# A change to a kernel

A Trainium2 kernel in Tile for eight cores. Each change is traced through the code before it is run; then its result is given, and at the end why.

## The inputs

From the reference program:

~~~python
D_MODEL = 1024
BATCH = 1
SEQ = 1024
DEPTH = 1
CHUNK = 64
Q_BLOCK = 128
SB_HEADS = 8
SB_HEAD_DIM = 64
SB_WIDTH = SB_HEADS * SB_HEAD_DIM
HG_HEADS = 4
HG_HEAD_DIM = 128
HG_WIDTH = HG_HEADS * HG_HEAD_DIM
N_BRANCHES = 2
IN_COLS = 3 * SB_WIDTH + 4 * HG_WIDTH + N_BRANCHES * D_MODEL
N_EXPERTS = 64
TOP_K = 8
N_GROUPS = 8
TOPK_GROUPS = 4
EXPERT_DIM = 256
SHARED_DIM = 256
ROUTED_SCALE = 2.5
DISPATCH_BLOCK = 256
N_MOD = 6
EPS = 1e-6
kernel_name = 'chunk_causal_sb_hgrn2_moe_block'
_drawn_inputs = setup_float32
def setup_float32(seed: int = 0) -> dict:
    key = jax.random.key(0)
    ks = jax.random.split(key, 22)
    f32 = jnp.float32
    L, D = DEPTH, D_MODEL
    def nrm(k, shape, scale):
        return jax.random.normal(k, shape, f32) * scale
    return {
        'x': nrm(ks[0], (BATCH, SEQ, D), 1.0),
        'c': nrm(ks[1], (BATCH, D), 1.0),
        'w_ada': nrm(ks[2], (L, D, N_MOD * D), 0.5 * D ** -0.5),
        'b_ada': nrm(ks[3], (L, N_MOD * D), 0.02),
        'norm1_g': 1.0 + nrm(ks[4], (L, D), 0.02),
        'w_in': nrm(ks[5], (L, D, IN_COLS), D ** -0.5),
        'sb_q_norm_g': 1.0 + nrm(ks[6], (L, SB_HEAD_DIM), 0.02),
        'sb_k_norm_g': 1.0 + nrm(ks[7], (L, SB_HEAD_DIM), 0.02),
        'hg_lb_logits': nrm(ks[8], (DEPTH + 1, HG_WIDTH), 0.1),
        'hg_norm_g': 1.0 + nrm(ks[9], (L, HG_HEAD_DIM), 0.02),
        'w_branch_sb': nrm(ks[10], (L, SB_WIDTH, D), SB_WIDTH ** -0.5),
        'w_branch_hg': nrm(ks[11], (L, HG_WIDTH, D), HG_WIDTH ** -0.5),
        'w_out': nrm(ks[12], (L, D, D), D ** -0.5),
        'norm2_g': 1.0 + nrm(ks[13], (L, D), 0.02),
        'w_router': nrm(ks[14], (L, D, N_EXPERTS), D ** -0.5),
        'router_bias': nrm(ks[15], (L, N_EXPERTS), 0.01),
        'w_e_gate': nrm(ks[16], (L, N_EXPERTS, D, EXPERT_DIM), D ** -0.5),
        'w_e_up': nrm(ks[17], (L, N_EXPERTS, D, EXPERT_DIM), D ** -0.5),
        'w_e_down': nrm(ks[18], (L, N_EXPERTS, EXPERT_DIM, D), EXPERT_DIM ** -0.5),
        'w_s_gate': nrm(ks[19], (L, D, SHARED_DIM), D ** -0.5),
        'w_s_up': nrm(ks[20], (L, D, SHARED_DIM), D ** -0.5),
        'w_s_down': nrm(ks[21], (L, SHARED_DIM, D), SHARED_DIM ** -0.5),
    }
def setup_float32(seed=0):
    import zlib
    import numpy as np
    out = dict(_drawn_inputs(seed))
    spreads = {}
    factors = {'norm1_g': 4.263,
     'sb_q_norm_g': 23.255,
     'sb_k_norm_g': 25.587,
     'hg_lb_logits': 7.787,
     'hg_norm_g': 6.083,
     'norm2_g': 7.397,
     'router_bias': 5.227}
    for name, (base, spread) in spreads.items():
        noise = np.random.default_rng([zlib.crc32(name.encode()), seed]).standard_normal(out[name].shape)
        drawn = base * np.exp(spread * noise) if base else spread * noise
        out[name] = __import__('jax').numpy.asarray(drawn.astype(out[name].dtype))
    for name, factor in factors.items():
        out[name] = (out[name] * factor).astype(out[name].dtype)
    return out
def setup_inputs():
    return {k: jnp.asarray(v).astype(jnp.bfloat16) for k, v in setup_float32(0).items()}
~~~

## The kernel

This version passes the check below. Parts that the changes do not touch are left out, as marked.

~~~python
import concourse.bass as bass
from concourse import mybir
F32 = mybir.dt.float32
BF = mybir.dt.bfloat16
F16 = mybir.dt.float16
AF = mybir.ActivationFunctionType
OP = mybir.AluOpType
AX = mybir.AxisListType
I32 = mybir.dt.int32
NB = 18
ALL = ("core_a", "core_b", "hbm")
GRP = [list(range(8))]
# ... lines 13 to 20 left out
def kernel(tc, ins, outs):
    nc = tc.nc
    V, S, G, T, Y = nc.vector, nc.scalar, nc.gpsimd, nc.tensor, nc.sync
# ... lines 24 to 28 left out
    with es:
        cst = es.enter_context(tc.sbuf_pool(name="cst", bufs=1))
        sm = cst.tile([30, 128], BF, name="sm")
        Y.dma_start(out=sm[0:8, :], in_=ins["c"][0, :].rearrange("(k p) -> k p", p=128))
        Y.dma_start(out=sm[8:16, :], in_=ins["norm1_g"][0, :].rearrange("(k p) -> k p", p=128))
        Y.dma_start(out=sm[16:24, :], in_=ins["norm2_g"][0, :].rearrange("(k p) -> k p", p=128))
        Y.dma_start(out=sm[24:30, :], in_=ins["b_ada"][0, :].rearrange("(k p) -> k p", p=128))
        idb = cst.tile([128, 128], BF, name="idb")
        idf = cst.tile([128, 128], F32, name="idf")
        onesf = cst.tile([128, 128], F32, name="onesf")
        G.memset(onesf[:], 1.0)
        G.affine_select(out=idf[:], in_=onesf[:], pattern=[[-1, 128]], compare_op=OP.is_equal, fill=0.0, base=0, channel_multiplier=1)
        G.tensor_copy(idb[:], idf[:])
        mh = cst.tile([128, 16], F32, name="mh")
        G.memset(mh[:], -0.5)
        h2d = nc.dram_tensor("h2d", [1152, 1024], BF)
        accd = nc.dram_tensor("accd", [1152, 1024], BF)
        A1 = cst.tile([128, 8], F32, name="A1")
        A2 = cst.tile([128, 8], F32, name="A2")
        modall = cst.tile([128, 8, 6], F32, name="modall")
        mv = modall[:].rearrange("p r j -> p (r j)")
# ... lines 50 to 53 left out
        sgn = cst.tile([128, 512], F32, name="sgn")
        sgm = cst.tile([128, 2048], F32, name="sgm")
        xo = cst.tile([128, 1024], BF, name="xo")
        x1 = cst.tile([128, 1024], F32, name="x1")
        g2B = cst.tile([128, 1024], F32, name="g2B")
        h2T = cst.tile([128, 2, 8, 128], BF, name="h2T")
# ... lines 60 to 63 left out
        R1 = esM.enter_context(tc.sbuf_pool(name="R1", bufs=1, side="right"))
        wb = R1.tile([128, 8, 1024], BF, name="wb")
        wo = R1.tile([128, 8, 1024], BF, name="wo")
        wr = R1.tile([128, 8, 64], BF, name="wr")
        rbias = R1.tile([128, 64], BF, name="rbias")
        ngb = R1.tile([128, 128], BF, name="ngb")
        g1B = R1.tile([128, 1024], F32, name="g1B")
        A2B = R1.tile([128, 1024], F32, name="A2B")
        s2B = R1.tile([128, 1024], F32, name="s2B")
        esP = es.enter_context(contextlib.ExitStack())
        ps = esP.enter_context(tc.psum_pool(name="ps", bufs=2))
        def bank(nm, tag, bufs=2):
            return ps.tile([128, 512], F32, name=nm, tag=tag, bufs=bufs)
        def bankT(nm):
# ... lines 78 to 85 stand in the diff
        hqT = A0.tile([128, 1024], F32, name="hqT")
        lbc = A0.tile([128, 2], F32, name="lbc")
        bT = A0.tile([128, 2], F32, name="bT")
        ggb = A0.tile([128, 2, 64], BF, name="ggb")
        lrow = A0.tile([2, 128], BF, name="lrow")
        tmp = A0.tile([128, 1024], F32, name="tmp")
        fg = A0.tile([128, 1024], F32, name="fg")
        gc = A0.tile([128, 16, 64], F32, name="gc")
        ge = A0.tile([128, 16, 64], F32, name="ge")
        rst = A0.tile([128, 16, 64], BF, name="rst")
        eref = A0.tile([128, 16], F32, name="eref")
        elst = A0.tile([128, 16], F32, name="elst")
# ... lines 98 to 117 stand in the diff
                Y.dma_start(out=xa[:, t, :], in_=x[0, t * 128:(t + 1) * 128, :])
            w_in = ins["w_in"][0]
            hd = pid // 2
            for j, col in enumerate((hd * 128 + 1536, hd * 128 + 2560)):
                Y.dma_start(out=wt[:, :, j * 128:(j + 1) * 128], in_=w_in[:, bass.ds(col, 128)].rearrange("(k p) c -> p k c", p=128))
            for j, col in enumerate((pid * 64, pid * 64 + 512, pid * 64 + 2048, pid * 64 + 1024)):
                Y.dma_start(out=wn[:, :, j * 64:(j + 1) * 64], in_=w_in[:, bass.ds(col, 64)].rearrange("(k p) c -> p k c", p=128))
            Y.dma_start(out=xo[:], in_=x[0, bass.ds(pid * 128, 128), :])
            Y.dma_start(out=lrow[:], in_=ins["hg_lb_logits"][:, bass.ds(hd * 128, 128)])
            Y.dma_start(out=ggb[:, 0, :], in_=ins["sb_q_norm_g"][0:1, :].to_broadcast([128, 64]))
            Y.dma_start(out=ggb[:, 1, :], in_=ins["sb_k_norm_g"][0:1, :].to_broadcast([128, 64]))
            Y.dma_start(out=ngb[:], in_=ins["hg_norm_g"][0:1, :].to_broadcast([128, 128]))
            Y.dma_start(out=wb[:, 0:4, :], in_=ins["w_branch_sb"][0].rearrange("(k p) c -> p k c", p=128))
            Y.dma_start(out=wb[:, 4:8, :], in_=ins["w_branch_hg"][0].rearrange("(k p) c -> p k c", p=128))
            for h in range(2):
                Y.dma_start(out=wo[:, h * 4:h * 4 + 4, :], in_=ins["w_out"][0, h * 512:h * 512 + 512, :].rearrange("(k p) c -> p k c", p=128))
            with tc.manual_schedule(engines={mybir.EngineType.PE, mybir.EngineType.Activation, mybir.EngineType.DVE}):
                smf = u1.tile([30, 128], F32, name="smf")
                G.tensor_copy(smf[:], sm[:])
                pt = bank("pt", "g", 1)
                T.transpose(pt[:, 0:30], smf[:], idf[0:30, 0:30])
                S.copy(smT[:, 0:30], pt[:, 0:30])
                cs = u1.tile([128, 8], F32, name="cs")
                csh = u1.tile([128, 8, 2], BF, name="csh")
                S.activation(cs[:], smT[:, 0:8], AF.Sigmoid)
# ... lines 143 to 145 left out
                pm = bank("pm", "o", 1)
                for j in range(6):
                    for k in range(8):
                        for h in range(2):
                            T.matmul(pm[:, j:j + 1], lhsT=wada[:, k, j * 128:(j + 1) * 128], rhs=csh[:, k, h:h + 1], start=(k == 0 and h == 0), stop=(k == 7 and h == 1))
                mmine = u1.tile([128, 6], F32, name="mmine")
                V.tensor_add(mmine[:], pm[:, 0:6], smT[:, 24:30])
                with tc.collective(replica_groups=GRP, shared_outs=[modall[:]], sems=1) as cc:
                    n = cc.remote_dma_broadcast_einops(modall[:], mmine[:], remote_sem=cc.sems[0], repeat="R p f -> S p R f")
                    cc.wait_inc(cc.sems[0], n, acquire=[modall[:]])
                ss = u1.tile([128, 8], F32, name="ss")
                for t in range(8):
                    pT = bankT("pT")
                    for k in range(8):
# ... lines 160 to 168 stand in the diff
            V.tensor_copy(rhl1[:, 0, :], r1[:])
            V.tensor_sub(rhl1[:, 1, :], r1[:], rhl1[:, 0, :])
            for c in range(2):
                prb = bank("prb", "z")
                for t in range(4):
                    for h in range(2):
                        T.matmul(prb[:, t * 128:(t + 1) * 128], lhsT=rhl1[:, h, c * 4 + t:c * 4 + t + 1].to_broadcast([128, 128]), rhs=idb[:], start=h == 0, stop=h == 1)
                S.copy(rB[:, c * 512:(c + 1) * 512], prb[:])
            V.tensor_scalar(A1[:], mv[:, 8:16], 1.0, None, OP.add)
            V.tensor_mul(A1[:], A1[:], smT[:, 8:16])
            sh1_hl = u1.tile([128, 8, 2], BF, name="sh1_hl")
            V.tensor_copy(sh1_hl[:, :, 0], mv[:, 0:8])
            V.tensor_sub(sh1_hl[:, :, 1], mv[:, 0:8], sh1_hl[:, :, 0])
            for k in range(8):
                S.activation(wt16[:, k, :], wt[:, k, :], AF.Copy, scale=A1[:, k:k + 1])
                V.tensor_scalar(wh[:, k, :], wn[:, k, :], A1[:, k:k + 1], None, OP.mult)
                V.scalar_tensor_tensor(wl[:, k, :], in0=wn[:, k, :], scalar=A1[:, k:k + 1], in1=wh[:, k, :], op0=OP.mult, op1=OP.subtract)
            lrf = u1.tile([2, 128], F32, name="lrf")
            V.tensor_copy(lrf[:], lrow[:])
            pl = bank("pl", "h")
            T.transpose(pl[:, 0:2], lrf[:], idf[0:2, 0:2])
            ld = u1.tile([128, 1], F32, name="ld")
            ll = u1.tile([128, 2], F32, name="ll")
            V.tensor_copy(ll[:], pl[:, 0:2])
            V.tensor_sub(ld[:], ll[:, 0:1], ll[:, 1:2])
            S.activation(lbc[:, 0:1], ld[:], AF.Sigmoid)
            V.tensor_scalar(lbc[:, 1:2], lbc[:, 0:1], -1.0, 1.0, OP.mult, OP.add)
            pb2 = bank("pb2", "o", 1)
            pb2v = pb2[:, 0:4].rearrange("p (m h) -> p m h", h=2)
            for m in range(2):
                for k in range(8):
                    T.matmul(pb2v[:, m, :], lhsT=wt[:, k, m * 128:(m + 1) * 128], rhs=sh1_hl[:, k, :], start=k == 0, stop=k == 7)
# ... lines 201 to 206 stand in the diff
                    for k in range(8):
                        T.matmul(pf[:], lhsT=wt16[:, k, m * 128:(m + 1) * 128], rhs=xT[:, k, c * 512:(c + 1) * 512], start=k == 0, stop=k == 7)
                    V.tensor_mul(dst[:, c * 512:(c + 1) * 512], pf[:], rB[:, c * 512:(c + 1) * 512])
            gef = ge[:].rearrange("p a b -> p (a b)")
            S.activation(fT[:], fT[:], AF.Sigmoid, bias=bT[:, 0:1])
            S.activation(fg[:], fT[:], AF.Identity, scale=lbc[:, 1:2], bias=lbc[:, 0:1])
            S.activation(tmp[:], hqT[:], AF.Sigmoid, bias=bT[:, 1:2])
            V.scalar_tensor_tensor(hqT[:], in0=hqT[:], scalar=bT[:, 1:2], in1=tmp[:], op0=OP.add, op1=OP.mult)
            V.tensor_scalar(fT[:], fg[:], -1.0, 1.0, OP.mult, OP.add)
            S.activation(fg[:], fg[:], AF.Ln)
            V.tensor_tensor_scan(gc[:].rearrange("p a b -> p (a b)"), rst[:].rearrange("p a b -> p (a b)"), fg[:], 0.0, OP.mult, OP.add)
            V.tensor_sub(ge[:], gc[:], gc[:, :, 31:32].to_broadcast([128, 16, 64]))
            S.activation(tmp[:], gef, AF.Exp)
            S.activation(fg[:], gef, AF.Exp, scale=-1.0)
            qe, ke = hqT, fT
            V.tensor_mul(qe[:], hqT[:], tmp[:])
            V.tensor_mul(ke[:], fT[:], fg[:])
            S.activation(eref[:], gc[:, :, 31], AF.Exp)
            S.activation(elst[:], gc[:, :, 63], AF.Exp)
            S.activation(edf[:], ge[:, :, 63], AF.Exp)
            pb = bank("pb", "g", 1)
            for k in range(8):
                for h in range(2):
# ... lines 230 to 235 stand in the diff
                    if k < 7:
                        T.matmul(pn[:, 0:256], lhsT=xT[:, k, t * 128:(t + 1) * 128], rhs=wh[:, k, :], start=k == 0, stop=False)
# ... lines 238 to 341 stand in the diff
            ab = u2.tile([128, 1024], BF, name="ab", bufs=2)
            for c0 in range(0, n, 512):
                w = min(512, n - c0)
                pz = bank("pz", "z")
                T.matmul(pz[:, 0:w], lhsT=QT[:, b, :], rhs=K1T[:].rearrange("p t c -> p (t c)")[:, c0:c0 + w], start=True, stop=False)
                T.matmul(pz[:, 0:w], lhsT=QT[:, b, :], rhs=K2T[:].rearrange("p t c -> p (t c)")[:, c0:c0 + w], start=False, stop=True)
                S.activation(kap[:, c0:c0 + w], pz[:, 0:w], AF.Sigmoid, scale=-0.125)
            G.affine_select(out=kap[:, n - 128:n], in_=kap[:, n - 128:n], pattern=[[-1, 128]], compare_op=OP.is_gt, fill=1.0, base=0, channel_multiplier=1)
            G.memset(Pb[:, n:n + 1], 1.0)
# ... lines 351 to 375 stand in the diff
                nn = 2 * b + i
                if nn < 15:
                    V.scalar_tensor_tensor(st[:, nn + 1, :], in0=st[:, nn, :], scalar=elst[:, nn:nn + 1], in1=kv[:, i, :], op0=OP.mult, op1=OP.add)
            sp = u2.tile([128, 2, 64], F32, name="sp", bufs=2)
            V.tensor_mul(sp[:], st[:, 2 * b:2 * b + 2, :], eref[:, 2 * b:2 * b + 2].unsqueeze(2).to_broadcast([128, 2, 64]))
            pcv = ph[:, 256:384].rearrange("p (a h b) -> p h a b", h=2, b=32)
            qev = qe[:, sl].rearrange("p (a h b) -> p h a b", h=2, b=32)
            T.matmul(pcv[:, 0], lhsT=keAf[:, sl], rhs=qev[:, 0], start=True, stop=True)
# ... lines 384 to 403 stand in the diff
        esA.close()
        X = es.enter_context(tc.sbuf_pool(name="X", bufs=1, reuse_waits="tile"))
        weg = X.tile([128, 8, 8, 2, 256], BF, name="weg")
        wed = X.tile([128, 8, 2, 1024], BF, name="wed")
        esU = es.enter_context(contextlib.ExitStack())
        u5 = esU.enter_context(tc.sbuf_pool(name="u5", bufs=1, side="right", reuse_waits="tile"))
        osb = oall[:, :, 0:64]
        ohg = oall[:, :, 64:128]
        och = u5.tile([128, 512], F32, name="och")
        V.tensor_mul(och[:].rearrange("p (r d) -> p r d", d=64), ohg, ohg)
        experts = []
        for e in range(8):
            gate_src = oall[0:1, 0, 0:2] if e < 4 else gates[0:1, 0:2]
            experts.append((e, gate_src))
        def load_expert(e, src):
            G.tensor_copy(weg[0:1, e, 0, :, 0:1], src.unsqueeze(2))
            G.tensor_copy(wed[0:1, e, 0, 0:1], src[:, 0:1])
            Y.dma_start(out=weg[:, e, :, 0, :], in_=ins["w_e_gate"][0, e].rearrange("(k p) c -> p k c", p=128))
            Y.dma_start(out=weg[:, e, :, 1, :], in_=ins["w_e_up"][0, e].rearrange("(k p) c -> p k c", p=128))
            Y.dma_start(out=wed[:, e, :, :], in_=ins["w_e_down"][0, e].rearrange("(k p) c -> p k c", p=128))
# ... lines 424 to 426 left out
        V.tensor_reduce(rs4[:], och[:].rearrange("p (h d) -> p h d", d=128), axis=AX.X, op=OP.add)
        V.tensor_scalar(rs4[:], rs4[:], 1.0 / 128, 1e-6, OP.mult, OP.add)
        G.tensor_tensor(rs4[:], rs4[:], mh[:, 0:4], OP.pow)
        for h in range(4):
            V.scalar_tensor_tensor(och[:, h * 128:(h + 1) * 128].rearrange("p (r d) -> p r d", d=64), in0=ohg[:, 2 * h:2 * h + 2, :], scalar=rs4[:, h:h + 1], in1=sgn[:, h * 128:(h + 1) * 128].rearrange("p (r d) -> p r d", d=64), op0=OP.mult, op1=OP.mult)
        hl = u5.tile([128, 2, 2, 512], BF, name="hl")
        def hilo_T(half, src, dst):
            as_src = lambda ap: ap.rearrange("p (r d) -> p r d", d=64) if len(src.shape) == 3 else ap
            S.copy(as_src(hl[:, half, 0, :]), src)
            V.tensor_sub(as_src(hl[:, half, 1, :]), src, as_src(hl[:, half, 0, :]))
            pT = bankT("pT")
            for h in range(2):
                for k in range(4):
                    T.transpose(pT[:, h * 4 + k, :], hl[:, half, h, k * 128:(k + 1) * 128], idb[:])
            for h in range(2):
                (S.copy if h else V.tensor_copy)(dst[:, h, half * 4:half * 4 + 4, :], pT[:, h * 4:h * 4 + 4, :])
# ... lines 443 to 449 left out
        for br in range(2):
            for c in range(2):
                pbr = bank("pbr", "zh"[br])
# ... lines 453 to 456 left out
        for c in range(2):
            cs_ = slice(c * 512, (c + 1) * 512)
            V.tensor_mul(m1[:, cs_], pbs[0, c][:], sgm[:, cs_])
            V.tensor_mul(m2[:, cs_], pbs[1, c][:], sgm[:, 1024 + c * 512:1536 + c * 512])
            V.tensor_add(m1[:, cs_], m1[:, cs_], m2[:, cs_])
            hilo_T(c, m1[:, cs_], mT)
        pouts = [bank("pout", "o", 1), bank("pout2", "g", 1)]
# ... lines 464 to 468 left out
        for c in range(2):
            cs_ = slice(c * 512, (c + 1) * 512)
            V.tensor_mul(x1[:, cs_], pouts[c][:], g1B[:, cs_])
            V.tensor_add(x1[:, cs_], x1[:, cs_], xo[:, cs_])
            S.activation(m2[:, cs_], x1[:, cs_], AF.Square, accum_out=ss2[:, c:c + 1])
        r2 = u5.tile([128, 1], F32, name="r2")
        V.tensor_add(r2[:], ss2[:, 0:1], ss2[:, 1:2])
        V.tensor_scalar(r2[:], r2[:], 1.0 / 1024, 1e-6, OP.mult, OP.add)
        G.tensor_tensor(r2[:], r2[:], mh[:, 0:1], OP.pow)
        h2 = m1
        for c in range(2):
            cs_ = slice(c * 512, (c + 1) * 512)
            V.scalar_tensor_tensor(h2[:, cs_], in0=x1[:, cs_], scalar=r2[:, 0:1], in1=A2B[:, cs_], op0=OP.mult, op1=OP.mult)
            V.tensor_add(h2[:, cs_], h2[:, cs_], s2B[:, cs_])
            V.tensor_copy(h2hi[:, cs_], h2[:, cs_])
        with tc.collective(replica_groups=GRP, shared_outs=[gall[:], h2d[:, :]], sems=2) as cc:
            n1 = cc.remote_dma_broadcast_einops(h2d[0:1024, :], h2hi[:], remote_sem=cc.sems[0], repeat="R p f -> S (R p) f")
            for c in range(2):
                cs_ = slice(c * 512, (c + 1) * 512)
                V.tensor_sub(hl[:, 0, c, :], h2[:, cs_], h2hi[:, cs_])
                pT = bankT("pT")
                for k in range(4):
                    T.transpose(pT[:, k, :], h2hi[:, c * 512 + k * 128:c * 512 + k * 128 + 128], idb[:])
                    T.transpose(pT[:, 4 + k, :], hl[:, 0, c, k * 128:(k + 1) * 128], idb[:])
                S.copy(h2T[:, 0, c * 4:c * 4 + 4, :], pT[:, 0:4, :])
                V.tensor_copy(h2T[:, 1, c * 4:c * 4 + 4, :], pT[:, 4:8, :])
            plb = bank("plb", "h")
            pl = plb[:, 0:64]
            for k in range(8):
                for h in range(2):
                    T.matmul(pl, lhsT=h2T[:, h, k, :], rhs=wr[:, k, :], start=(k == 0 and h == 0), stop=(k == 7 and h == 1))
            sc = u5.tile([128, 64], F32, name="sc")
            S.activation(sc[:], pl, AF.Sigmoid)
            ch = u5.tile([128, 64], F32, name="ch")
            V.tensor_add(ch[:], sc[:], rbias[:])
            m8 = u5.tile([128, 8, 8], F32, name="m8")
            for g in range(8):
                V.max(m8[:, g, :], ch[:, g * 8:(g + 1) * 8])
# ... lines 507 to 512 left out
            ga = gs[:].unsqueeze(2).to_broadcast([128, 8, 8])
            gb = gs[:].unsqueeze(1).to_broadcast([128, 8, 8])
# ... lines 515 to 519 left out
            V.tensor_reduce(rank[:], cgt[:], axis=AX.X, op=OP.add)
# ... lines 521 to 523 left out
            V.tensor_scalar(gp[:], gm[:], 1e30, -1e30, OP.mult, OP.add)
            mc = u5.tile([128, 8, 8], F32, name="mc")
            chv = ch[:].rearrange("p (a b) -> p a b", b=8)
            V.tensor_mul(mc[:], chv, gm[:].unsqueeze(2).to_broadcast([128, 8, 8]))
            V.tensor_add(mc[:], mc[:], gp[:].unsqueeze(2).to_broadcast([128, 8, 8]))
# ... lines 529 to 538 left out
            V.tensor_reduce(wsum[:], wsel[:], axis=AX.X, op=OP.add)
            wrc = u5.tile([128, 1], F32, name="wrc")
            V.reciprocal(wrc[:], wsum[:])
            V.tensor_scalar(gates[:], wsel[:], wrc[:, 0:1], 2.5, OP.mult, OP.mult)
            wsg = wb[:, 0:4, :].rearrange("p a (b c d) -> p (a b) c d", b=2, c=2)
            wsd = wb[:, 4:6, :]
            Y.dma_start(out=wsg[:, :, 0, :], in_=ins["w_s_gate"][0].rearrange("(k p) c -> p k c", p=128))
            Y.dma_start(out=wsg[:, :, 1, :], in_=ins["w_s_up"][0].rearrange("(k p) c -> p k c", p=128))
            Y.dma_start(out=wsd, in_=ins["w_s_down"][0].rearrange("(k p) c -> p k c", p=128))
# ... lines 548 to 550 left out
            pg = bank("pgs", "o", 1)
            for k in range(8):
                T.matmul(pg[:], lhsT=h2T[:, 0, k, :], rhs=wsg[:, k, :, :].rearrange("p a c -> p (a c)"), start=k == 0, stop=k == 7)
            sgs = m2[:, 0:256]
            S.activation(sgs, pg[:, 0:256], AF.Sigmoid)
            V.tensor_mul(sgs, sgs, pg[:, 0:256])
            acs = hl[:, 1, 0, 0:256]
            V.tensor_mul(acs, sgs, pg[:, 256:512])
            pT = bankT("pT")
            for k in range(2):
                T.transpose(pT[:, k, :], hl[:, 1, 0, k * 128:(k + 1) * 128], idb[:])
            aTs = hl[:, 1, 1, 0:256].rearrange("p (k c) -> p k c", k=2)
            S.copy(aTs, pT[:, 0:2, :])
            for c in range(2):
                pd = bank("pds", "z")
                for k in range(2):
                    T.matmul(pd[:], lhsT=aTs[:, k, :], rhs=wsd[:, k, c * 512:(c + 1) * 512], start=k == 0, stop=k == 1)
                S.copy(sgm[:, c * 512:(c + 1) * 512], pd[:])
            cc.wait_inc(cc.sems[1], n2, acquire=[gall[:]])
            cc.wait_inc(cc.sems[0], n1, acquire=[h2d[:, :]])
# ... lines 571 to 573 left out
        with contextlib.ExitStack() as e7:
            u7 = e7.enter_context(tc.sbuf_pool(name="u7", bufs=1, side="right", reuse_waits="tile"))
            ps = e7.enter_context(tc.psum_pool(name="ps7", bufs=1))
# ... lines 577 to 602 left out
            pp = ps.tile([128, 2, 64], F32, name="pp", tag="a", bufs=2)
# ... lines 604 to 609 left out
            V.tensor_tensor_scan(incf, rst8[:].rearrange("p e t -> p (e t)"), tot[:], 0.0, OP.mult, OP.add)
            nbc = u7.tile([128, 8, 8], F32, name="nbc")
            V.tensor_tensor(nbc[:], inc[:, :, 7:8].to_broadcast([128, 8, 8]), cj[:].unsqueeze(1).to_broadcast([128, 8, 8]), OP.is_gt)
            nb = u7.tile([128, 8], F32, name="nb")
            V.tensor_reduce(nb[:], nbc[:], axis=AX.X, op=OP.add)
            bi = u7.tile([128, 8], F32, name="bi")
            V.tensor_tensor_scan(bi[:], nb[:], nb[:], 0.0, OP.add, OP.bypass)
# ... lines 617 to 619 left out
            V.tensor_tensor(ebc[:], iNB[:].unsqueeze(2).to_broadcast([128, NB, 8]), bi[:].unsqueeze(1).to_broadcast([128, NB, 8]), OP.is_ge)
            eb = u7.tile([128, NB], F32, name="eb")
            V.tensor_reduce(eb[:], ebc[:], axis=AX.X, op=OP.add)
            ebi = u7.tile([128, NB], I32, name="ebi")
            V.tensor_scalar(ebi[:], eb[:], 7.0, None, OP.min)
            sl = u7.tile([128, 64], F32, name="sl")
            V.tensor_sub(sl[:], incf, tot[:])
            V.tensor_add(sl[:], sl[:], pp[:, 0, :])
            V.scalar_tensor_tensor(sl[:], in0=sl[:], scalar=16384.0, in1=Mf[:], op0=OP.add, op1=OP.mult)
            sli = u7.tile([128, 64], I32, name="sli")
            V.tensor_scalar(sli[:], sl[:], -16384.0, None, OP.add)
# ... lines 631 to 639 left out
            V.tensor_add(blv, blv, sb[:].unsqueeze(2).to_broadcast([128, 8, 8]))
# ... lines 641 to 643 left out
            V.tensor_scalar(nrem[:], rem[:, 64 - NA:64], -1.0, None, OP.mult)
            for j in range(64 - NA, 64):
                S.activation(oh[:, j, :], i128[:], AF.Square, bias=nrem[:, j - 64 + NA:j - 63 + NA])
            S.activation(oh[:, 64 - NA:64, :], oh[:, 64 - NA:64, :], AF.Relu, bias=1.0, scale=-1.0)
            rv = u7.tile([128, 64, 2, NB], F16, name="rv")
            rq = u7.tile([128, 64, NB], F16, name="rq")
            V.tensor_tensor(rq[:], blk[:].unsqueeze(2).to_broadcast([128, 64, NB]), iNB[:].unsqueeze(1).to_broadcast([128, 64, NB]), OP.is_equal)
            G.tensor_tensor(rv[:, :, 1, :], rq[:], gmf.unsqueeze(2).to_broadcast([128, 64, NB]), OP.mult)
            V.tensor_tensor(rv[:, :, 0, :].rearrange("p (e t) b -> p e t b", t=8), rq[:].rearrange("p (e t) b -> p e t b", t=8), tokid[:].unsqueeze(1).unsqueeze(3).to_broadcast([128, 8, 8, NB]), OP.mult)
            for j in range(64 - NA):
                (G if j % 6 == 5 else V).tensor_scalar(oh[:, j, :], i128[:], rem[:, j:j + 1], None, OP.is_equal)
            pi = ps.tile([128, 2, NB], F32, name="pi", tag="a", bufs=2)
# ... lines 656 to 661 left out
            V.scalar_tensor_tensor(emp[:], in0=emp[:], scalar=dump[:, 0:1], in1=pi[:, 0, :], op0=OP.mult, op1=OP.add)
            idx = u7.tile([128, NB], I32, name="idx")
            V.tensor_scalar(idx[:], emp[:], -1.0, None, OP.add)
            def gather(idx_ap):
                xg = u7.tile([128, 1024], BF, name="xg", bufs=6)
                G.indirect_dma_start(out=xg[:], out_offset=None, in_=h2d[:, :], in_offset=bass.IndirectOffsetOnAxis(ap=idx_ap, axis=0))
                return xg
            def up(er, xg, gsl_ap):
                pT = ps.tile([128, 8, 128], BF, name="pT", tag="t", bufs=2)
                for k in range(8):
                    T.transpose(pT[:, k, :], xg[:, k * 128:(k + 1) * 128], idb[:])
                xgT = u7.tile([128, 8, 128], BF, name="xgT", bufs=2)
                V.tensor_copy(xgT[:], pT[:])
                pg = ps.tile([128, 512], F32, name="pg", tag="g", bufs=2)
                for k in range(8):
                    T.matmul(pg[:], lhsT=xgT[:, k, :], rhs=weg[:, bass.ds(er, 1), k, :, :].rearrange("p e a c -> p (e a c)"), start=k == 0, stop=k == 7)
                sg = u7.tile([128, 256], F32, name="sg", bufs=2)
                S.activation(sg[:], pg[:, 0:256], AF.Sigmoid)
                sg2 = u7.tile([128, 256], F32, name="sg2", bufs=2)
                V.scalar_tensor_tensor(sg2[:], in0=sg[:], scalar=gsl_ap, in1=pg[:, 0:256], op0=OP.mult, op1=OP.mult)
                ac = u7.tile([128, 256], BF, name="ac", bufs=2)
                V.tensor_mul(ac[:], sg2[:], pg[:, 256:512])
                return ac
            def down(er, ac, idx_ap):
                pA = ps.tile([128, 2, 128], BF, name="pA", tag="a", bufs=2)
                for k in range(2):
                    T.transpose(pA[:, k, :], ac[:, k * 128:(k + 1) * 128], idb[:])
                aT = u7.tile([128, 2, 128], BF, name="aT", bufs=2)
                S.copy(aT[:], pA[:])
                pd = ps.tile([128, 1024], F32, name="pd", tag="d", bufs=1)
                for c in range(2):
                    for k in range(2):
                        T.matmul(pd[:, c * 512:(c + 1) * 512], lhsT=aT[:, k, :], rhs=wed[:, bass.ds(er, 1), k, c * 512:(c + 1) * 512].rearrange("p e c -> p (e c)"), start=k == 0, stop=k == 1)
# ... lines 695 to 741 left out
        le = es.enter_context(tc.sbuf_pool(name="le", bufs=1, reuse_waits="tile"))
        pe = es.enter_context(tc.psum_pool(name="pe", bufs=2, reuse_waits="tile"))
# ... lines 744 to 746 left out
        with tc.collective(replica_groups=GRP, shared_outs=[t[:] for t in red + fall], shared_ins=[accd[0:1024, :]], sems=4) as cc:
            ns = [cc.remote_dma_broadcast_einops(red[c][:], accd[0:1024, c * 512:(c + 1) * 512], remote_sem=cc.sems[c], rearrange="R (S p) f -> S p R f") for c in range(2)]
            fs = []
            for c in range(2):
                cs_ = slice(c * 512, (c + 1) * 512)
                cc.wait_inc(cc.sems[c], ns[c], acquire=[red[c][:]])
                pr = pe.tile([128, 512], F32, name="prr")
# ... lines 754 to 758 left out
                fs.append(cc.remote_dma_broadcast_einops(fall[c][:], fin[c][:], remote_sem=cc.sems[2 + c], repeat="R p f -> S p R f"))
# ... lines 760 to 764 left out
~~~

## The check

Each version is built for the chip and then run in the instruction-level simulator with its race detector on. The run must end, and the outputs must be finite and agree with the reference within bounds. A version can fail by a data race, a semaphore race, a deadlock, NaN or inf, wrong values, a read of memory that it has not written, or a refusal by the build. The simulator fills memory that was never written with NaN and refuses most reads of bytes that still belong to an earlier tile. Tile gives a tile its slot at its first write; tiles of one tag take their slots in the order in which the code first writes them, while other ready work may be reordered; a deadlock over slots is found when the kernel is built.

## Change 1, to the kernel above

~~~diff
--- before.py
+++ after.py
@@ -78,8 +78,8 @@
             return ps.tile([128, 8, 128], BF, name=nm, tag="t", bufs=2)
         esA = es.enter_context(contextlib.ExitStack())
         A0 = esA.enter_context(tc.sbuf_pool(name="A0", bufs=1))
-        zb = A0.tile([128, 1024], BF, name="zb")
-        G.memset(zb[:], 0.0)
+        zb = h2T[:, 0].rearrange("p k c -> p (k c)")
+        G.memset(zb, 0.0)
         hTo = A0.tile([128, 2, 8, 128], BF, name="hTo")
         nat = A0.tile([128, 8, 256], F32, name="nat")
         fT = A0.tile([128, 1024], F32, name="fT")
@@ -98,20 +98,30 @@
         edf = A0.tile([128, 16], F32, name="edf")
         G.memset(rst[:], 1.0)
         G.memset(rst[:, :, 0:1], 0.0)
+        Q1 = A0.tile([128, 8, 128], BF, name="Q1")
+        K1 = A0.tile([128, 8, 128], BF, name="K1")
+        K2 = A0.tile([128, 8, 128], BF, name="K2")
+        QT = A0.tile([128, 8, 128], BF, name="QT")
+        K1T = A0.tile([128, 8, 128], BF, name="K1T")
+        K2T = A0.tile([128, 8, 128], BF, name="K2T")
+        vhl = A0.tile([128, 8, 128], BF, name="vhl")
+        gg = A0.tile([128, 64], F32, name="gg")
+        rs = A0.tile([128, 16], F32, name="rs")
+        sq2 = fg[:].rearrange("p (t c) -> p t c", c=128)
+        qk = nat[:, :, 0:128].rearrange("p t (a d) -> p t a d", d=64)
         with contextlib.ExitStack() as e1:
             u1 = e1.enter_context(tc.sbuf_pool(name="u1", bufs=1))
             wada = u1.tile([128, 8, 768], BF, name="wada")
             xa = u1.tile([128, 8, 1024], BF, name="xa")
             wt = u1.tile([128, 8, 256], BF, name="wt")
-            sq = u1.tile([128, 1024], BF, name="sq")
-            sqv = u1.tile([128, 1024], BF, name="sqv")
+            sq, sqv = (hTo[:, h].rearrange("p k c -> p (k c)") for h in range(2))
             wt16 = u1.tile([128, 8, 256], F16, name="wt16")
             rB = u1.tile([128, 1024], F32, name="rB")
             xT = u1.tile([128, 8, 1024], BF, name="xT")
             wh = u1.tile([128, 8, 256], BF, name="wh")
             wl = u1.tile([128, 8, 256], BF, name="wl")
             wn = u1.tile([128, 8, 256], BF, name="wn")
-            xoT = u1.tile([128, 8, 128], F32, name="xoT")
+            xoT = ge[:].rearrange("p a b -> p (a b)").rearrange("p (k c) -> p k c", c=128)
             for h in range(2):
                 Y.dma_start(out=wada[:, h * 4:h * 4 + 4, :], in_=ins["w_ada"][0, h * 512:h * 512 + 512, :].rearrange("(k p) c -> p k c", p=128))
             for t in range(8):
@@ -160,9 +170,9 @@
                         T.transpose(pT[:, k, :], xa[:, t, k * 128:(k + 1) * 128], idb[:])
                     (V.tensor_copy if t % 4 == 3 else S.copy)(xT[:, :, t * 128:(t + 1) * 128], pT[:])
                     if t % 4 != 3:
-                        V.tensor_tensor_reduce(sqv[:], xa[:, t, :], xa[:, t, :], 1.0, 0.0, OP.mult, OP.add, ss[:, t:t + 1])
+                        V.tensor_tensor_reduce(sqv, xa[:, t, :], xa[:, t, :], 1.0, 0.0, OP.mult, OP.add, ss[:, t:t + 1])
                     else:
-                        S.activation(sq[:], xa[:, t, :], AF.Square, accum_out=ss[:, t:t + 1])
+                        S.activation(sq, xa[:, t, :], AF.Square, accum_out=ss[:, t:t + 1])
             V.tensor_scalar(r1[:], ss[:], 1.0 / 1024, 1e-6, OP.mult, OP.add)
             G.tensor_tensor(r1[:], r1[:], mh[:, 0:8], OP.pow)
             rhl1 = u1.tile([128, 2, 8], BF, name="rhl1")
@@ -201,6 +211,23 @@
             bt1 = u1.tile([128, 2], F32, name="bt1")
             V.tensor_copy(bt1[:], pb2v[:, :, 0])
             V.tensor_add(bT[:], bt1[:], pb2v[:, :, 1])
+            pT = bankT("pT")
+            for k in range(8):
+                T.transpose(pT[:, k, :], xo[:, k * 128:(k + 1) * 128], idb[:])
+            sso = u1.tile([128, 1], F32, name="sso")
+            ro = u1.tile([128, 1], F32, name="ro")
+            S.activation(sq, xo[:], AF.Square, accum_out=sso[:])
+            V.tensor_scalar(ro[:], sso[:], 1.0 / 1024, 1e-6, OP.mult, OP.add)
+            G.tensor_tensor(ro[:], ro[:], mh[:, 0:1], OP.pow)
+            pro = bank("pro", "o", 1)
+            T.matmul(pro[:, 0:128], lhsT=ro[:].to_broadcast([128, 128]), rhs=idf[:], start=True, stop=True)
+            roB = u1.tile([128, 128], F32, name="roB")
+            V.tensor_copy(roB[:], pro[:, 0:128])
+            V.tensor_mul(xoT, pT[:], roB[:].unsqueeze(1).to_broadcast([128, 8, 128]))
+            for k in range(8):
+                S.activation(xoT[:, k, :], xoT[:, k, :], AF.Identity, bias=mv[:, k:k + 1], scale=A1[:, k:k + 1])
+            S.copy(hTo[:, 0], xoT)
+            V.tensor_sub(hTo[:, 1], xoT, hTo[:, 0])
             for m, dst in ((0, fT), (1, hqT)):
                 for c in range(2):
                     pf = bank("pf", "z")
@@ -230,6 +257,8 @@
                     T.matmul(pb[:, 0:256], lhsT=sh1_hl[:, k, h:h + 1].to_broadcast([128, 128]), rhs=wn[:, k, :], start=(k == 0 and h == 0), stop=(k == 7 and h == 1))
             bnat = u1.tile([128, 256], F32, name="bnat")
             S.copy(bnat[:], pb[:, 0:256])
+            V.tensor_mul(gg[:], ggb[:, 0, :], ggb[:, 1, :])
+            rsv = rs[:].rearrange("p (t a) -> p t a", a=2)
             for t in range(8):
                 pn = bank("pn", "h")
                 for k in range(8):
@@ -238,104 +267,84 @@
                     T.matmul(pn[:, 0:256], lhsT=xT[:, k, t * 128:(t + 1) * 128], rhs=wl[:, k, :], start=False, stop=False, skip_group_check=True)
                 T.matmul(pn[:, 0:256], lhsT=xT[:, 7, t * 128:(t + 1) * 128], rhs=wh[:, 7, :], start=False, stop=True)
                 V.scalar_tensor_tensor(nat[:, t, :], in0=pn[:, 0:256], scalar=r1[:, t:t + 1], in1=bnat[:], op0=OP.mult, op1=OP.add)
-                if t == 3:
+                if t % 4 == 3:
+                    g = t // 4
+                    a, z = g * 4, g * 4 + 4
+                    V.tensor_mul(sq2[:, a:z, :], nat[:, a:z, 0:128], nat[:, a:z, 0:128])
+                    V.tensor_reduce(rs[:, 8 * g:8 * g + 8], sq2[:, a:z, :].rearrange("p t (a d) -> p (t a) d", d=64), axis=AX.X, op=OP.add)
+                    V.tensor_scalar(rs[:, 8 * g:8 * g + 8], rs[:, 8 * g:8 * g + 8], 1.0 / 64, 1e-6, OP.mult, OP.add)
+                    G.tensor_tensor(rs[:, 8 * g:8 * g + 8], rs[:, 8 * g:8 * g + 8], mh[:, 0:8], OP.pow)
+                    V.tensor_mul(qk[:, a:z], qk[:, a:z], rsv[:, a:z, :].unsqueeze(3).to_broadcast([128, 4, 2, 64]))
+                    V.tensor_mul(qk[:, a:z, 1, :], qk[:, a:z, 1, :], gg[:].unsqueeze(1).to_broadcast([128, 4, 64]))
+                    S.copy(Q1[:, a:z, 0:64], qk[:, a:z, 0, :])
+                    V.tensor_sub(Q1[:, a:z, 64:128], qk[:, a:z, 0, :], Q1[:, a:z, 0:64])
+                    kb = qk[:, a:z, 1, :].unsqueeze(2).to_broadcast([128, 4, 2, 64])
+                    K1v = K1[:, a:z, :].rearrange("p t (a d) -> p t a d", a=2)
+                    S.copy(K1v, kb)
+                    V.tensor_sub(K2[:, a:z, :].rearrange("p t (a d) -> p t a d", a=2), kb, K1v)
+                    S.copy(vhl[:, a:z, 0:64], nat[:, a:z, 192:256])
+                    V.tensor_sub(vhl[:, a:z, 64:128], nat[:, a:z, 192:256], vhl[:, a:z, 0:64])
                     pT = bankT("pT")
-                    for k in range(8):
-                        T.transpose(pT[:, k, :], xo[:, k * 128:(k + 1) * 128], idb[:])
-                    sso = u1.tile([128, 1], F32, name="sso")
-                    ro = u1.tile([128, 1], F32, name="ro")
-                    S.activation(sq[:], xo[:], AF.Square, accum_out=sso[:])
-                    V.tensor_scalar(ro[:], sso[:], 1.0 / 1024, 1e-6, OP.mult, OP.add)
-                    G.tensor_tensor(ro[:], ro[:], mh[:, 0:1], OP.pow)
-                    pro = bank("pro", "h")
-                    T.matmul(pro[:, 0:128], lhsT=ro[:].to_broadcast([128, 128]), rhs=idf[:], start=True, stop=True)
-                    roB = u1.tile([128, 128], F32, name="roB")
-                    V.tensor_copy(roB[:], pro[:, 0:128])
-                    V.tensor_mul(xoT[:], pT[:], roB[:].unsqueeze(1).to_broadcast([128, 8, 128]))
-                    for k in range(8):
-                        S.activation(xoT[:, k, :], xoT[:, k, :], AF.Identity, bias=mv[:, k:k + 1], scale=A1[:, k:k + 1])
-                    S.copy(hTo[:, 0], xoT[:])
-                    V.tensor_sub(hTo[:, 1], xoT[:], hTo[:, 0])
+                    for i in range(4):
+                        T.transpose(pT[:, i, :], Q1[:, a + i, :], idb[:])
+                        T.transpose(pT[:, 4 + i, :], K1[:, a + i, :], idb[:])
+                    S.copy(QT[:, a:z, :], pT[:, 0:4, :])
+                    S.copy(K1T[:, a:z, :], pT[:, 4:8, :])
+                    pT = bankT("pT")
+                    for i in range(4):
+                        T.transpose(pT[:, i, :], K2[:, a + i, :], idb[:])
+                    S.copy(K2T[:, a:z, :], pT[:, 0:4, :])
             V.tensor_scalar(A2[:], mv[:, 32:40], 1.0, None, OP.add)
             V.tensor_mul(A2[:], A2[:], smT[:, 16:24])
         u2 = esA.enter_context(tc.sbuf_pool(name="u2", bufs=1, reuse_waits="tile"))
-        sq2 = u2.tile([128, 8, 128], F32, name="sq2")
-        qk = u2.tile([128, 8, 2, 64], F32, name="qk")
-        Q1 = u2.tile([128, 8, 128], BF, name="Q1")
-        K1 = u2.tile([128, 8, 128], BF, name="K1")
-        K2 = u2.tile([128, 8, 128], BF, name="K2")
-        QT = u2.tile([128, 8, 128], BF, name="QT")
-        K1T = u2.tile([128, 8, 128], BF, name="K1T")
-        K2T = u2.tile([128, 8, 128], BF, name="K2T")
         wgs = []
         for ch in range(5):
             wg = u2.tile([128, 8, 512], BF, name="wg", bufs=2)
             Y.dma_start(out=wg[:], in_=ins["w_in"][0][:, 3072 + ch * 512:3584 + ch * 512].rearrange("(k p) c -> p k c", p=128))
             wgs.append(wg)
         keA = u2.tile([128, 16, 2, 32], F32, name="keA")
-        ib = u2.tile([128, 8, 128], F32, name="ib")
         st = u2.tile([128, 16, 64], F32, name="st")
         Y.dma_start(out=wr[:], in_=ins["w_router"][0].rearrange("(k p) c -> p k c", p=128))
         Y.dma_start(out=rbias[:], in_=ins["router_bias"][0:1, :].to_broadcast([128, 64]))
         for t in range(9):
-            Y.dma_start(out=accd[t * 128:(t + 1) * 128, :], in_=zb[:])
-        Y.dma_start(out=h2d[1024:1152, :], in_=zb[:])
-        G.memset(ib[:], 0.0)
-        G.tensor_copy(ib[0:64, :, 0:64], nat[0:64, :, 128:192])
-        G.tensor_copy(ib[64:128, :, 64:128], nat[64:128, :, 128:192])
+            Y.dma_start(out=accd[t * 128:(t + 1) * 128, :], in_=zb)
+        Y.dma_start(out=h2d[1024:1152, :], in_=zb)
         G.memset(keA[:], 0.0)
         G.tensor_copy(keA[:, :, 0, :], ke[:].rearrange("p (a h b) -> p a h b", h=2, b=32)[:, :, 0, :])
         keAf = keA[:].rearrange("p a h b -> p (a h b)")
         cm = u2.tile([128, 128], F32, name="cm")
         G.affine_select(out=cm[:], in_=onesf[:], pattern=[[1, 128]], compare_op=OP.is_ge, fill=0.0, base=0, channel_multiplier=-1)
         G.memset(cm[0:64, 64:128], 0.0)
-        vhl = u2.tile([128, 8, 128], BF, name="vhl")
-        gg = u2.tile([128, 64], F32, name="gg")
-        V.tensor_mul(gg[:], ggb[:, 0, :], ggb[:, 1, :])
-        rs = u2.tile([128, 16], F32, name="rs")
-        rsv = rs[:].rearrange("p (t a) -> p t a", a=2)
-        for g in range(2):
-            a, z = g * 4, g * 4 + 4
-            V.tensor_mul(sq2[:, a:z, :], nat[:, a:z, 0:128], nat[:, a:z, 0:128])
-            V.tensor_reduce(rs[:, 8 * g:8 * g + 8], sq2[:, a:z, :].rearrange("p t (a d) -> p (t a) d", d=64), axis=AX.X, op=OP.add)
-            V.tensor_scalar(rs[:, 8 * g:8 * g + 8], rs[:, 8 * g:8 * g + 8], 1.0 / 64, 1e-6, OP.mult, OP.add)
-            G.tensor_tensor(rs[:, 8 * g:8 * g + 8], rs[:, 8 * g:8 * g + 8], mh[:, 0:8], OP.pow)
-            V.tensor_mul(qk[:, a:z], nat[:, a:z, 0:128].rearrange("p t (a d) -> p t a d", d=64), rsv[:, a:z, :].unsqueeze(3).to_broadcast([128, 4, 2, 64]))
-            V.tensor_mul(qk[:, a:z, 1, :], qk[:, a:z, 1, :], gg[:].unsqueeze(1).to_broadcast([128, 4, 64]))
-            S.copy(Q1[:, a:z, 0:64], qk[:, a:z, 0, :])
-            V.tensor_sub(Q1[:, a:z, 64:128], qk[:, a:z, 0, :], Q1[:, a:z, 0:64])
-            kb = qk[:, a:z, 1, :].unsqueeze(2).to_broadcast([128, 4, 2, 64])
-            K1v = K1[:, a:z, :].rearrange("p t (a d) -> p t a d", a=2)
-            S.copy(K1v, kb)
-            V.tensor_sub(K2[:, a:z, :].rearrange("p t (a d) -> p t a d", a=2), kb, K1v)
-            S.copy(vhl[:, a:z, 0:64], nat[:, a:z, 192:256])
-            V.tensor_sub(vhl[:, a:z, 64:128], nat[:, a:z, 192:256], vhl[:, a:z, 0:64])
-            pT = bankT("pT")
-            for t in range(4):
-                T.transpose(pT[:, t, :], Q1[:, a + t, :], idb[:])
-                T.transpose(pT[:, 4 + t, :], K1[:, a + t, :], idb[:])
-            S.copy(QT[:, a:z, :], pT[:, 0:4, :])
-            S.copy(K1T[:, a:z, :], pT[:, 4:8, :])
-            pT = bankT("pT")
-            for t in range(4):
-                T.transpose(pT[:, t, :], K2[:, a + t, :], idb[:])
-            S.copy(K2T[:, a:z, :], pT[:, 0:4, :])
-        def gate_chunk(b):
-            pg = bank("pg", "g", 1)
-            for k in range(8):
-                for h in range(2):
-                    T.matmul(pg[:], lhsT=hTo[:, h, k, :], rhs=wgs[b][:, k, :], start=(k == 0 and h == 0), stop=(k == 7 and h == 1))
-            if b == 0:
+        V.memset(st[:, 0, :], 0.0)
+        kaps, phs, gpl, rhls = {}, {}, [], []
+        rowv = ((g1B, mv[:, 16:24]), (A2B, A2[:]), (s2B, mv[:, 24:32]), (g2B, mv[:, 40:48]))
+        for j, (dst, srow) in enumerate(rowv):
+            rhl = u2.tile([128, 2, 8], BF, name=f"rhl{j}")
+            G.tensor_copy(rhl[:, 0, :], srow)
+            G.tensor_sub(rhl[:, 1, :], srow, rhl[:, 0, :])
+            rhls.append(rhl)
+        def gate_mm(i):
+            ch, m = divmod(i, 16)
+            if m == 0:
+                gpl.append(bank("pg", "g", 1))
+            pg, k, h = gpl[ch], m // 2, m % 2
+            T.matmul(pg[:], lhsT=hTo[:, h, k, :], rhs=wgs[ch][:, k, :], start=m == 0, stop=m == 15)
+            if m == 15 and ch == 0:
                 sg = u2.tile([128, 512], F32, name="sg")
                 S.activation(sg[:], pg[:], AF.Sigmoid)
                 V.tensor_mul(sgn[:], pg[:], sg[:])
-                G.tensor_tensor(sgn[:].rearrange("p (h d) -> p h d", d=128), sgn[:].rearrange("p (h d) -> p h d", d=128), ngb[:].unsqueeze(1).to_broadcast([128, 4, 128]), OP.mult)
-            else:
-                S.activation(sgm[:, (b - 1) * 512:b * 512], pg[:], AF.Sigmoid)
-        for b in range(3):
-            gate_chunk(b)
-        V.memset(st[:, 0, :], 0.0)
-        for b in range(8):
+                sg3 = sgn[:].rearrange("p (h d) -> p h d", d=128)
+                G.tensor_tensor(sg3, sg3, ngb[:].unsqueeze(1).to_broadcast([128, 4, 128]), OP.mult)
+            elif m == 15:
+                S.activation(sgm[:, (ch - 1) * 512:ch * 512], pg[:], AF.Sigmoid)
+        def rows(i):
+            j, c = divmod(i, 2)
+            pr = bank("pr", "z")
+            for k in range(4):
+                for h in range(2):
+                    T.matmul(pr[:, k * 128:(k + 1) * 128], lhsT=rhls[j][:, h, c * 4 + k:c * 4 + k + 1].to_broadcast([128, 128]), rhs=idb[:], start=h == 0, stop=h == 1)
+            S.copy(rowv[j][0][:, c * 512:(c + 1) * 512], pr[:])
+        def att1(b):
             n = 128 * (b + 1)
             kap = u2.tile([128, 1024], F32, name="kap", bufs=2)
             Pb = u2.tile([128, 1025], F32, name="Pb", bufs=2)
@@ -351,25 +360,34 @@
             kr = kap[:, 0:n][:, ::-1]
             V.tensor_tensor_scan(Pb[:, 0:n][:, ::-1], kr, kr, 1.0, OP.mult, OP.bypass)
             V.tensor_sub(ab[:, 0:n], Pb[:, 1:n + 1], Pb[:, 0:n])
+            kaps[b] = ab
+        def att2(b):
+            ab = kaps[b]
             pa = bankT("pT")
             for t in range(b + 1):
                 T.transpose(pa[:, t, :], ab[:, t * 128:(t + 1) * 128], idb[:])
             aT = u2.tile([128, 8, 128], BF, name="aT", bufs=2)
             S.copy(aT[:, 0:b + 1, :], pa[:, 0:b + 1, :])
+            return aT
+        def att3(b, aT):
             po = bank("po", "o", 1)
             for t in range(b + 1):
                 T.matmul(po[:, 0:128], lhsT=aT[:, t, :], rhs=vhl[:, t, :], start=t == 0, stop=t == b)
             olo = u2.tile([128, 64], F32, name="olo", bufs=2)
             S.copy(olo[:], po[:, 64:128])
             V.tensor_add(mine_o[:, b, 0:64], po[:, 0:64], olo[:])
-            if b in (1, 3):
-                gate_chunk(3 + b // 2)
+        def hg1(b):
             sl = slice(b * 128, (b + 1) * 128)
             ph = bank("ph", "h")
             T.transpose(ph[:, 0:128], ke[:, sl], idf[:])
             kn = u2.tile([128, 128], F32, name="kn", bufs=2)
             S.copy(kn[:], ph[:, 0:128])
-            T.matmul(ph[:, 128:256], lhsT=kn[:], rhs=ib[:, b, :], start=True, stop=True)
+            phs[b] = ph, kn
+        def hg2(b):
+            sl = slice(b * 128, (b + 1) * 128)
+            ph, kn = phs[b]
+            for i in range(2):
+                T.matmul(ph[:, 128 + 64 * i:192 + 64 * i], lhsT=kn[64 * i:64 * i + 64, :], rhs=nat[64 * i:64 * i + 64, b, 128:192], start=True, stop=True)
             kv = u2.tile([128, 2, 64], F32, name="kv", bufs=2)
             V.tensor_mul(kv[:], ph[:, 128:256].rearrange("p (a b) -> p a b", b=64), edf[:, 2 * b:2 * b + 2].unsqueeze(2).to_broadcast([128, 2, 64]))
             for i in range(2):
@@ -384,20 +402,33 @@
             T.matmul(pcv[:, 1], lhsT=ke[:, sl], rhs=qev[:, 1], start=True, stop=True)
             sct = u2.tile([128, 128], F32, name="sct", bufs=2)
             V.tensor_mul(sct[:], ph[:, 256:384], cm[:])
+            phs[b] = ph, sct, sp
+        def hg3(b):
+            sl = slice(b * 128, (b + 1) * 128)
+            ph, sct, sp = phs[b]
             T.matmul(ph[:, 384:512], lhsT=sct[:], rhs=nat[:, b, 128:192].unsqueeze(1).to_broadcast([128, 2, 64]), start=True, stop=False)
             T.matmul(ph[:, 384:512], lhsT=qe[:, sl], rhs=sp[:].rearrange("p a b -> p (a b)"), start=False, stop=True)
             S.copy(mine_o[0:64, b, 64:128], ph[0:64, 384:448])
             S.copy(mine_o[64:128, b, 64:128], ph[64:128, 448:512])
-        for j, (dst, srow) in enumerate(((g1B, mv[:, 16:24]), (A2B, A2[:]), (s2B, mv[:, 24:32]), (g2B, mv[:, 40:48]))):
-            rhl = u2.tile([128, 2, 8], BF, name="rhl", bufs=2)
-            G.tensor_copy(rhl[:, 0, :], srow)
-            G.tensor_sub(rhl[:, 1, :], srow, rhl[:, 0, :])
-            for c in range(2):
-                pr = bank("pr", "g", 1)
-                for k in range(4):
-                    for h in range(2):
-                        T.matmul(pr[:, k * 128:(k + 1) * 128], lhsT=rhl[:, h, c * 4 + k:c * 4 + k + 1].to_broadcast([128, 128]), rhs=idb[:], start=h == 0, stop=h == 1)
-                S.copy(dst[:, c * 512:(c + 1) * 512], pr[:])
+        with tc.manual_schedule(engines={mybir.EngineType.PE}):
+            for b in range(9):
+                if b < 8:
+                    hg1(b)
+                    att1(b)
+                if b:
+                    aT = att2(b - 1)
+                    hg3(b - 1)
+                if b < 8:
+                    for i in range(10 * b, 10 * b + 5):
+                        gate_mm(i)
+                    hg2(b)
+                    if b:
+                        att3(b - 1, aT)
+                    for i in range(10 * b + 5, 10 * b + 10):
+                        gate_mm(i)
+                    rows(b)
+                else:
+                    att3(b - 1, aT)
         with tc.collective(replica_groups=GRP, shared_outs=[oall[:]], sems=1) as cc:
             n = cc.remote_dma_broadcast_einops(oall[:], mine_o[:], remote_sem=cc.sems[0], rearrange="R p S f -> S p R f")
             cc.wait_inc(cc.sems[0], n, acquire=[oall[:]])
~~~

### Trace

1. Hunks, in order.
 - `zb` becomes a bf16 view of `h2T[:, 0]`.
 - Seven bf16 tiles plus `gg` and `rs` move from `u2` to `A0`. `sq2` views `fg`, `qk` views `nat[:, :, 0:128]`, `sq`/`sqv` view `hTo`, and `xoT` views `ge`.
 - The `xo` block moves before the `pf` loop; `pro` goes from tag `h` to tag `o`, 1 slot.
 - The q/k work moves inside the `pn` loop at t = 3 and t = 7.
 - `ib` is removed. `rhl` becomes four named tiles.
 - The b loop is split into `att1..3`, `hg1..3`, `gate_mm` and `rows` under a PE manual schedule. `pr` moves from tag `g` to tag `z`. In `hg2`, one K=128 matmul becomes two K=64 matmuls.

2. `zb`: does anything overwrite the zeros before the DMAs read them? `G.memset(zb, 0.0)` writes 128 × 1024 bf16. Nine `accd` DMAs and one `h2d` DMA read them. The next write is `S.copy(h2T[:, 0, ...], pT[:, 0:4, :])`, after the attention collective in program order and on the same tile, so Tile's WAR tracking orders it. Closed.

3. `sq`/`sqv` on `hTo`: each is [128, 1024] bf16, and their contents are scratch. `S.activation(sq, xo[:], AF.Square, ...)` precedes `S.copy(hTo[:, 0], xoT)`, both on the same bytes of one tracked tile. The final contents are the hi/lo split. The first reader is `gate_mm`, later. Closed.

4. `xoT` on `ge`: 128 × 1024 fp32 both ways. Its last reader is `V.tensor_sub(hTo[:, 1], xoT, hTo[:, 0])`; the first real write of `ge` is `V.tensor_sub(ge[:], gc[:], ...)`, later in the text. `gef` is formed after the `pf` loop. The `V.tensor_mul(xoT, pT[:], roB...)` has one PSUM input, which is legal. `pro` in tag `o` follows `pb2`, whose last read is `V.tensor_add(bT[:], ...)`, emitted just before. No slot cycle.

5. `sq2` on `fg`: `V.tensor_mul(ke[:], fT[:], fg[:])` reads `fg` before the `pn` loop, and nothing printed reads it after that. `qk` in place: at t=3, `sq2[:, 0:4]` takes the squares first, `rs[:, 0:8]` is reduced and raised to -0.5, then `qk[:, 0:4]` is scaled. At t=7 slices 4:8 and `rs[:, 8:16]` are used. `hg2`/`hg3` read only columns 128:192 and `vhl` reads 192:256, so the in-place scaling harms nobody. `gg` is written before the loop. All of QT, K1T and K2T are filled: 0:4, then 4:8.

6. Space. `A0` gains 14336 + 256 + 64 − 2048 = 12608 bytes and `u1` loses 4096 + 4096 = 8192; net growth is 4416 bytes. The printed tiles sum to about 26432 (`cst`) + 46464 (`R1`) + 54288 (`A0`) + about 72400 (`u1`) = about 199600, against about 212992 usable. The tiles of lines 50–53 and 60–63 are left out, so the total cannot be formed.

7. PE order and slots in the b loop.
 - b=0: `hg1(0)` takes `ph` slot 0, `att1(0)` one `pz`, ten gate matmuls into `pg` chunk 0, `hg2(0)`, `rows(0)` one `pr`.
 - b=1: `hg1(1)` takes `ph` slot 1, then `att2(0)`, `hg3(0)` finishes `ph(0)`. Gate steps 10–14, `hg2(1)`, `att3(0)`; step 15 closes chunk 0 and step 16 opens chunk 1 once the sigmoid and product have read `pg`.
 - b=2: `ph(2)` needs slot 0, freed by the `mine_o` copies of `hg3(0)`, already issued.
 - b=7: steps 70–79, the last at m=15 of chunk 4. b=8: `att2(7)`, `hg3(7)`, `att3(7)`.

 `ab`, `aT`, `kn`, `sp`, `sct` have 2 slots each and at most two live. The third `wg` load waits on chunk 0, which needs only `wgs[0]`. No cycle appears.

8. `rhl{j}`: each is written on GpSimd from `mv` and `A2` before `rows` reads it; `rows(i)` runs j=0..3, c=0..1, eight calls. `A2` was written at the end of the e1 block. `rows` completes each 128-column group, start then stop, before the next begins, so its bank clears are harmless.

9. `hg2` matmuls: what do they name? `lhsT=kn[64 * i:64 * i + 64, :]`, `rhs=nat[64 * i:64 * i + 64, b, 128:192]`, output `ph[:, 128 + 64 * i:192 + 64 * i]`. For i=0 the operands start at partition 0; for i=1 at partition 64. So i=0 occupies array rows 0–63 and i=1 rows 64–127: two row tiles. Values: block i of `kn` times block i of `nat` equals what the zero-padded `ib` gave, so the arithmetic is right. Each group is one matmul, so clearing bits loses no sum.

10. Bank of those outputs: `ph` is [128, 512] fp32, 2048 bytes, one bank. Columns 128–191 and 192–255 lie in it, on all 128 partitions, 64 fp32 columns each. The two matmuls are adjacent on PE: no printed instruction stands between them, and the manual schedule keeps PE's program order.

11. Does queue order separate them? The Trainium skill's TensorEngine page states that matmuls in different row groups run concurrently, starting about 4 ns apart. Its PSUM page states that different row tiles may not access one bank at once, that software must synchronize them, and that two such writes raise the collision error from 4 fp32 columns upward; here there are 64. Tile gives two TensorE instructions queue order only and names row tiles as the exception. No printed line puts a wait between i=0 and i=1. The suspicion stands, for b = 0 through 7.

12. Is any other pair exposed? `pcv` and the 384:512 group use K=128 operands, covering all rows, so they overlap both row tiles and queue behind them. The transposes into `ph` use all 128 partitions. Only the `hg2` pair is affected.

13. Weighing. The aliases, the moved q/k work, slots and indices all close. The space total stays open because of unseen lines. What remains is the `hg2` pair: two row tiles writing one bank with nothing ordering them, present at every b on every schedule. The forecast is a PSUM bank conflict, reported as a race; the doubt is whether the race detector models concurrency between row tiles. If it does not, the version should pass, with the in-place `qk` the riskiest other access, closed by the readers that take only columns 128:256 afterwards.

Verdict before the run: it fails with a data race (chance of passing: 42 in 100).

### Result

The version failed with a data race.

~~~text
concourse.bass_interp.WorkerRaceCondition: Worker process crashed during simulation: 1 (exit code 1), 2 (exit code 1), 3 (exit code 1), 4 (exit code 1), 5 (exit code 1), 6 (exit code 1), 7 (exit code 1), 8 (exit code 1)
Worker 1 raised bass_rust.PsumBankConflict: PSUM bank conflict (core 0): PE WRITE(ph_862) and the earlier PE WRITE(ph_862) both use PSUM bank 7, partitions 0-31, and nothing orders them: the earlier instruction is PE instruction #819 and engine PE is only synchronized with PE instructions through #784. PSUM collision: two Tensor Engine matmuls from different row tiles (stationary operands at SBUF partitions 0 and 64, tiling mode 64x128) write the same PSUM bank quadrant (partitions 0-127 and 0-127) without ordering. The PE array runs different row tiles of one tiling mode concurrently; on trn2 [cut]
Prior Instruction I-885 :  PE Matmult out=[dt.float32@ph_862_set+128:[[512, 128], [1, 64]]] in=[dt.float32@nat_152_set+128:[[2048, 64], [1, 64]], dt.float32@kn_864_set:[[128, 64], [1, 128]]] start_tensor_calc=True stop_tensor_calc=True tile_size=(64, 128) tile_position=(0, 0)  layer=timed_kernel
Current Instruction I-886 :  PE Matmult out=[dt.float32@ph_862_set+192:[[512, 128], [1, 64]]] in=[dt.float32@nat_152_set+131200:[[2048, 64], [1, 64]], dt.float32@kn_864_set+8192:[[128, 64], [1, 128]]] start_tensor_calc=True stop_tensor_calc=True tile_size=(64, 128) tile_position=(64, 0)  update:S[PE_88]+=7 layer=timed_kernel
Prior Instruction Traceback:
File "kernel.py", line 424, in kernel
hg2(b)
File "kernel.py", line 390, in hg2
T.matmul(ph[:, 128 + 64 * i:192 + 64 * i], lhsT=kn[64 * i:64 * i + 64, :], rhs=nat[64 * i:64 * i + 64, b, 128:192], start=True, stop=True)
~~~

## Trying a fix

Steps 9 to 11 found it: instructions I-885 and I-886 are i=0 and i=1 of hg2, operands at partitions 0 and 64, both writing ph_862 in bank 7. One K=128 matmul against zero-padded ib removes the pair; all eight PSUM banks are already taken.

~~~diff
--- before.py
+++ after.py
@@ -304,4 +304,5 @@
             wgs.append(wg)
         keA = u2.tile([128, 16, 2, 32], F32, name="keA")
+        ib = u2.tile([128, 8, 128], F32, name="ib")
         st = u2.tile([128, 16, 64], F32, name="st")
         Y.dma_start(out=wr[:], in_=ins["w_router"][0].rearrange("(k p) c -> p k c", p=128))
@@ -310,4 +311,7 @@
             Y.dma_start(out=accd[t * 128:(t + 1) * 128, :], in_=zb)
         Y.dma_start(out=h2d[1024:1152, :], in_=zb)
+        G.memset(ib[:], 0.0)
+        G.tensor_copy(ib[0:64, :, 0:64], nat[0:64, :, 128:192])
+        G.tensor_copy(ib[64:128, :, 64:128], nat[64:128, :, 128:192])
         G.memset(keA[:], 0.0)
         G.tensor_copy(keA[:, :, 0, :], ke[:].rearrange("p (a h b) -> p a h b", h=2, b=32)[:, :, 0, :])
@@ -387,6 +391,5 @@
             sl = slice(b * 128, (b + 1) * 128)
             ph, kn = phs[b]
-            for i in range(2):
-                T.matmul(ph[:, 128 + 64 * i:192 + 64 * i], lhsT=kn[64 * i:64 * i + 64, :], rhs=nat[64 * i:64 * i + 64, b, 128:192], start=True, stop=True)
+            T.matmul(ph[:, 128:256], lhsT=kn[:], rhs=ib[:, b, :], start=True, stop=True)
             kv = u2.tile([128, 2, 64], F32, name="kv", bufs=2)
             V.tensor_mul(kv[:], ph[:, 128:256].rearrange("p (a b) -> p a b", b=64), edf[:, 2 * b:2 * b + 2].unsqueeze(2).to_broadcast([128, 2, 64]))
~~~

The single matmul covers all 128 rows, so no printed pair of row tiles shares a bank, and zero padding gives the same two products. ib adds 4096 bytes: the printed u2 tiles reach about 60560, below the roughly 72400 of u1 at the same place. The remaining risk is a fault later in the kernel that the early stop hid; the traced aliases and slots close, so passing is likely. Chance of passing: 84 in 100.

The patched version passed the check.

The pass confirms that one K=128 matmul in `hg2` removes the conflict, and that no further fault was hidden in the simulator; the patched version was not run on a chip. The patch cures the fault. It gives up the removal of `ib`: 4096 bytes of `u2` and three GpSimd instructions return, while the split b loop, the aliases and the moved q/k work stay.

## Why change 1 failed

The PSUM skill page gives the rule: different row tiles may not write one PSUM bank at the same time, and software must order them. The earlier kernel was protected because a single matmul over all 128 contraction rows wrote both column blocks, and one instruction has no partner to collide with.

A chip would be harmed: that page measures error 1004 from 4 fp32 columns per matmul. This kernel itself was not run on a chip.

The trace in hindsight. The forecast was right, and for the real cause. Step 11 decided it, on the row tiles found in step 9 and the shared bank in step 10; all three hold.

Recounted: net growth 4416 bytes, gate steps 70–79 ending at m=15 of chunk 4, 64 columns per matmul. One sentence of step 3 is not exact: `V.tensor_sub(hTo[:, 1], xoT, hTo[:, 0])` reads the high half before `gate_mm` does. It follows the copy that writes that half, on the same tracked tile, so the step's conclusion stands.

Step 6 could not form its total because of left-out lines. Step 13 left open whether the detector models row-tile concurrency. The result settles both: the program built and ran in the simulator, and the detector does model it. The patched version's pass fits the closed alias and slot steps in the simulator.

To carry over. When one full-height matmul is split into matmuls on partition slices of its operands, check whether the slices make different row tiles and whether their outputs share a PSUM bank and quadrant. Disjoint columns and queue order do not separate row tiles of one tiling mode.
